# A change to a kernel

A Trainium2 kernel in raw Bass. Each change is traced through the code before it is run; then its result is given, and at the end why.

## The inputs

From the reference program:

~~~python
D_MODEL = 2048
BATCH = 1
SEQ = 256
DEPTH = 2
HEAD_DIM = 128
N_HEADS_A = D_MODEL // HEAD_DIM
N_KV_A = 4
ROT_DIM = HEAD_DIM // 4
IDX_HEADS = 16
IDX_DIM = 64
IDX_ROT = IDX_DIM // 4
TOPK_MAX = 256
N_HEADS_B = D_MODEL // HEAD_DIM
N_KV_B = 4
BLOCK_Q = 128
PLE_DIM = 256
ROPE_THETA = 500000.0
LN_EPS = 1e-5
N_A_LAYERS = DEPTH // 2
N_B_LAYERS = DEPTH - N_A_LAYERS
ALPHA = (2.0 * DEPTH) ** 0.25
BETA = (8.0 * DEPTH) ** -0.25
WIDTH_A = N_HEADS_A * HEAD_DIM
KVW_A = N_KV_A * HEAD_DIM
SPLITS_A = tuple(int(c) for c in np.cumsum([WIDTH_A, KVW_A, KVW_A, WIDTH_A, IDX_HEADS * IDX_DIM, IDX_DIM]))
COLS_A = WIDTH_A + 2 * KVW_A + WIDTH_A + IDX_HEADS * IDX_DIM + IDX_DIM + IDX_HEADS
WIDTH_B = N_HEADS_B * HEAD_DIM
KVW_B = N_KV_B * HEAD_DIM
DEPTH_2 = 1
MIX_WIDTH = D_MODEL
MLA_WIDTH = D_MODEL // 2
HGRN_WIDTH = MIX_WIDTH - MLA_WIDTH
MLA_HEADS = 8
MLA_V_DIM = MLA_WIDTH // MLA_HEADS
MLA_NOPE_DIM = 128
MLA_ROPE_DIM = 64
MLA_Q_RANK = D_MODEL // 4
N_MOD = 6
def setup_inputs(seed=0):
    out = dict(first_inputs(seed))
    for name, value in second_inputs(seed + 1).items():
        if name != "x":
            out[name + "_2"] = value
    return out
def setup_inputs(seed=0):
    import zlib
    import numpy as np
    out = dict(_drawn_inputs(seed))
    spreads = {}
    factors = {'b_mod_2': 3.718,
     'post_mix_g_2': 4.153,
     'pre_mlp_g_2': 4.052,
     'post_mlp_g_2': 4.531,
     'q_norm_g_2': 8.0,
     'kv_norm_g_2': 8.0,
     'hgrn_norm_g_2': 18.612,
     'hgrn_lb_logits_fwd_2': 4.75,
     'hgrn_lb_logits_bwd_2': 4.359}
    for name, (base, spread) in spreads.items():
        noise = np.random.default_rng([zlib.crc32(name.encode()), seed]).standard_normal(out[name].shape)
        drawn = base * np.exp(spread * noise) if base else spread * noise
        out[name] = __import__('jax').numpy.asarray(drawn.astype(out[name].dtype))
    for name, factor in factors.items():
        out[name] = (out[name] * factor).astype(out[name].dtype)
    return out
~~~

## The kernel

This version passes the check below. Parts that the changes do not touch are left out, as marked.

~~~python
from collections import defaultdict, namedtuple
from contextlib import ExitStack
import concourse.bass as bass
from concourse import mybir
F32 = mybir.dt.float32
F32R = mybir.dt.float32r
I32 = mybir.dt.int32
U8 = mybir.dt.uint8
ACT = mybir.ActivationFunctionType
ALU = mybir.AluOpType
AXX = mybir.AxisListType.X
P = 128
RB = 2
T = RB * P
D = 2048
KT = D // P
# ... lines 17 to 19 left out
GROUP = NH // NKV
# ... lines 21 to 25 left out
LN_EPS, RMS_EPS = 1e-5, 1e-6
NEG = -1e30
# ... lines 28 to 41 left out
ROUNDS = N_SEL // 8
MLA_STD_SLOT = 36
# ... lines 44 to 50 stand in the diff
    ("b_kvq", 6, (0, 3, 3, 3, 2, 2), 4, 512), ("b_gate", 4, (2, 2, 2, 2), 4, 512), ("b_out", 4, (0, 2, 2, 2), 4, 512),
    ("ple1", 4, (0, 2, 2, 2), 4, 512),
    ("c_f", 4, (0, 3, 3, 3), 4, 512), ("c_hq", 2, (3, 3), 4, 512), ("c_hi", 2, (0, 0), 4, 512), ("c_mla", 2, (0, 0), 4, 416),
# ... lines 54 to 56 left out
THREE_RAW = ("c_hi", "c_mla", "c_hg", "uq", "ukv")
BY_ROWS = ("c_hi", "c_mla", "c_hg")
# ... lines 59 to 65 stand in the diff
def plan():
    out, v, g, s, m = {}, 0, 0, 0, 0
    for n, (name, units, mods, kq, width) in enumerate(STAGES):
        nxt = STAGES[n + 1][0] if n + 1 < len(STAGES) else None
        q0, t0 = [], []
# ... lines 71 to 80 left out
PLAN = plan()
def raw_plan():
    at, slots, counts, before = 0, [], [], []
    last, n = [-1] * 4, [0] * 4
    for st in PLAN.values():
        places = range(3 if st.name in THREE_RAW else 4)
        for _ in range(4 * st.units + sum(st.mods)):
# ... lines 88 to 91 left out
            before.append(last[k])
            last[k] = at
# ... lines 94 to 105 stand in the diff
    for st in PLAN.values():
        for u in range(st.units):
# ... lines 108 to 114 left out
def quarter_at(st, u, j):
    return st.q0[u] + j + LEAD[st.mods[u]][j]
# ... lines 117 to 130 left out
class Lane:
# ... lines 132 to 134 left out
    def at(self, key="step"):
        return self.base.get(key, 0) + self.n[key]
    def did(self, ins):
        ins.then_inc(self.step, 1)
        self.n["step"] += 1
    def sync(self):
        self.eng.wait_ge(self.step, self.at())
    def link(self, ins):
        self.did(ins)
        self.sync()
    def loop(self, count, per, body, first=0):
# ... lines 146 to 176 left out
def crossed(x, half, flip=False):
    (plane, _), d = x.ap[1], 0
# ... lines 179 to 181 left out
def build(nc, d, out):
    ctx = ExitStack()
    with ctx:
# ... lines 185 to 187 left out
        def _(eng):
            sync_program(nc, eng, m, d, out)
        @block.gpsimd
        def _(eng):
            pool_program(nc, eng, m, d)
        @block.scalar
        def _(eng):
            scalar_program(nc, eng, m, d)
        @block.vector
        def _(eng):
            vector_program(nc, eng, m, d)
        @block.tensor
        def _(eng):
            tensor_program(nc, eng, m, d)
def memory(nc, ctx, d, out):
    m = Names()
    def sb(name, shape, dt=F32):
        return ctx.enter_context(nc.sbuf_tensor(name, shape, dt))
    def ps(name, shape):
        return ctx.enter_context(nc.psum_tensor(name, shape, F32))
    def sem(name):
        return ctx.enter_context(nc.semaphore(name))
    arena = nc.alloc_sbuf_tensor("arena", [P, WORDS], F32)
    base = nc.lookup_mloc(arena).addr
    def at(name, word, shape, dt=F32):
        n = 1
        for x in shape[1:]:
            n *= x
        assert word + (n // 4 if dt == U8 else n) <= WORDS, (name, word + n)
        return nc.alloc_sbuf_tensor_at(name, shape, dt, offset=base + 4 * word)
# ... lines 218 to 228 left out
    m.spare = [[at(f"w_{part}_spare_{n}", word, [P, 2048], F32R) for part, word in zip(("high", "low"), words)] for n, words in enumerate(SPARE_SLOTS)]
    m.xh, m.xl = sb("x_high", [P, KT, T], F32R), sb("x_low", [P, KT, T], F32R)
    m.const = sb("const", [P, NCONST])
    m.ident, m.ones = m.const[:, C_IDENT:C_IDENT + P], m.const[:, C_ONES:C_ONES + P]
    m.tri, m.late, m.ge = (m.const[:, c:c + P] for c in (C_TRI, C_LATE, C_GE))
    m.cond = sb("cond_row", [P, D])
    m.modc = sb("mod_columns", [P, MOD_TILES])
    m.modr = sb("mod_rows", [64, P])
# ... lines 237 to 239 left out
    m.cs = sb("cos_sin", [P, 2, RB, NROT])
    m.st = sb("stats", [P, RB, 4, 6])
    m.mv = sb("mean_var", [P, 2 * RB, 2])
# ... lines 243 to 248 stand in the diff
    m.posf = at("positions_f", 4104, [P, 2 * RB])
    m.ang = at("angles", 4112, [P, RB, NROT])
# ... lines 251 to 319 left out
    m.h_md = at("h_spans", 18432, [P, 2, 9, P], F32R)
    m.h_mask = at("h_level_masks", 22784, [P, LEVELS - 1, P], U8)
# ... lines 322 to 329 stand in the diff
    m.ur = at("u_rows", 16384, [P, 2, RB, 512])
    m.z_pg = at_raw("z_row_post", 2048 * RAW_LAST[0][1], [P, D])
# ... lines 332 to 335 left out
    m.mod_d = nc.dram_tensor("mod_row", (6 * D,), F32).ap()
    m.res_d = nc.dram_tensor("residual_kept", (T, D), F32).ap()
    m.s_landed = [sem(f"quarter_landed_{j}") for j in range(4)]
    m.s_raw_used = sem("raw_used")
    m.s_w_high = sem("w_high")
    m.s_w_used = sem("w_used")
    m.s_x_high_ready = sem("x_high_ready")
    m.s_x_low_ready = sem("x_low_ready")
    m.s_y_ready = sem("y_ready")
# ... lines 345 to 350 left out
    m.s_rows2_landed = sem("rows2_landed")
    m.s_gain_rows_landed = sem("gain_rows_landed")
# ... lines 353 to 359 left out
    m.s_brow_landed = sem("brow_landed")
# ... lines 361 to 369 left out
    m.s_om_rows = sem("mix_rows_whole")
    m.s_var_ready = sem("var_ready")
# ... lines 372 to 431 left out
    m.s_m_done = sem("m_done")
# ... lines 433 to 454 left out
    m.s_h_qc = sem("h_qc")
# ... lines 456 to 461 stand in the diff
    m.s_h_mul = sem("h_mul")
# ... lines 463 to 471 left out
    m.s_g_free = [sem(f"product_free_{b}") for b in range(2)]
# ... lines 473 to 478 stand in the diff
def gemm_turns(st, turn, tail):
# ... lines 480 to 483 left out
def mod_gains(d, first):
# ... lines 485 to 491 stand in the diff
def scores(m, c):
# ... lines 493 to 497 left out
def sync_program(nc, sp, m, d, out):
    lane = Lane(sp, m.s_pe_step)
    def load_quarter(st, u, j, src):
        at = quarter_at(st, u, j)
        if RAW_BEFORE[at] >= 0:
            sp.wait_ge(m.s_raw_used, RAW_BEFORE[at] + 5)
        k = RAW_SLOT[at]
        sp.dma_start(m.raw[:, k, 0:st.kq * st.width], src).then_inc(m.s_landed[k], 16)
    def load_tile(at, src):
        sp.wait_ge(m.s_raw_used, RAW_BEFORE[at] + 5)
        k = RAW_SLOT[at]
        sp.dma_start(m.raw[:, k, :], src).then_inc(m.s_landed[k], 16)
    def load_unit(name, u, after=()):
        st = PLAN[name]
        for j in range(4):
            load_quarter(st, u, j, d.w[name][u, j])
            tile = tile_at(st, u, j)
            if tile:
                load_tile(tile[1], d.w_mod[tile[0]])
            if (u, j) in after:
                after[u, j]()
    def gemm(name, before_tail=None, next_too=True, after=()):
        st = PLAN[name]
# ... lines 521 to 530 left out
    def bring(tile, src, s):
        sp.dma_start(tile, src).then_inc(s, 16)
# ... lines 533 to 544 left out
    bring(m.h_mask[:], d.level_masks.rearrange("p (a b) -> p a b", a=LEVELS - 1), m.s_h_consts)
    with nc.allow_non_contiguous_dma(reason="128 gains"):
# ... lines 547 to 552 stand in the diff
        sp.wait_ge(m.s_a_done, NKV)
        bring(m.res[:], d.x.rearrange(tokens, p=P), m.s_x_landed)
# ... lines 555 to 578 left out
    bring(m.res_d.rearrange(tokens, p=P), m.res[:], m.s_res_stored)
    def unit_by_unit(name):
        for u in range(1 if name == "c_f" else 0, PLAN[name].units):
            load_unit(name, u)
            if name == "c_f" and u in (1, 2):
                sp.wait_ge(m.s_w_used, 4 * PLAN["c_f"].g0 + 8)
# ... lines 585 to 587 left out
            if name == "c_f" and u == 3:
                sp.wait_ge(m.s_w_used, 4 * (PLAN["c_f"].g0 + 2) + 4)
# ... lines 590 to 596 left out
    bring(m.cond[:], rows(d.c, D), m.s_cond_landed)
    unit_by_unit("c_om")
    def x_rows():
# ... lines 600 to 613 stand in the diff
    for rb in range(RB):
# ... lines 615 to 619 left out
    lane = Lane(pool, m.s_pool_step)
# ... lines 621 to 633 left out
def scalar_program(nc, act, m, d):
    lane = Lane(act, m.s_act_step)
    def high(st, u, js=range(4), aside=None):
# ... lines 637 to 644 left out
    def high_unit(name, u, js=range(4), aside=None):
        high(PLAN[name], u, js, aside)
# ... lines 647 to 649 left out
    def mod_store(part, first, last):
        act.wait_ge(m.s_mod_row, part)
        act.dma_start(m.mod_d[P * first:P * last].rearrange("(c p) -> c p", p=P), m.modr[0:last - first, :]).then_inc(m.s_mod_stored, 16)
    def mod_bias(first, last):
        act.dma_start(m.brow[0:last - first, :], d.b_mod.rearrange("(c p) -> c p", p=P)[first:last, :]).then_inc(m.s_brow_landed, 16)
        act.wait_ge(m.s_gain_ones, 1)
        for row, gain in mod_gains(d, first):
            act.dma_start(m.grow[row:row + KT, :], gain.rearrange("(c p) -> c p", p=P)).then_inc(m.s_brow_landed, 16)
    def gemm(name, take, next_too=True, late=0, aside=None):
        st = PLAN[name]
# ... lines 660 to 702 left out
    def std(first=0, last=RB):
# ... lines 704 to 706 left out
    def row_high(items, some):
        for i in some:
            rb, c = items[i]
            n = lane.n["T"]
            act.wait_ge(m.s_t_full[n % 2], n // 2 + 1)
            act.activation(m.xh[:, 4 * c:4 * c + 4, P * rb:P * rb + P], m.t[:, n % 2, :].rearrange("p (k t) -> p k t", k=4), ACT.Copy)\
               .then_inc(m.s_x_high_ready, 1)
            lane.n["T"] += 1
# ... lines 715 to 804 left out
    def rows_in(name, between=None):
# ... lines 806 to 819 left out
    high_unit("b_kvq", 0, [2])
    high_columns(4, 2)
    high_unit("b_kvq", 0, [3])
# ... lines 823 to 829 stand in the diff
            act.activation(m.b_kt[:].rearrange("p (a k) t -> p a (k t)", a=2), m.t[:], ACT.Copy).then_inc(m.s_b_k_copied, 1)
        t = b - B_DOTS_AT
        if 0 <= t < PAIRS:
            act.wait_ge(m.s_b_z, t + 1)
            for hh, bank in enumerate((m.t[:, 1], m.u[:, 1])):
# ... lines 835 to 837 left out
                act.activation(m.b_z11[:, h:h + HD], bank[:, T:384], ACT.Copy, scale=HD ** -0.5).then_inc(m.s_b_zc, 1)
        t = b - B_DOTS_AT + 1
        if 0 <= t < PAIRS:
            act.wait_ge(m.s_b_qtp, t + 1)
            act.activation(m.b_qt[:, t % 2], m.t[:, 0, :], ACT.Copy).then_inc(m.s_b_qtc, 1)
# ... lines 843 to 875 left out
        st = PLAN["ple1"]
# ... lines 877 to 940 left out
        st, done = PLAN[name], first
# ... lines 942 to 959 left out
    def ahead_of(name):
        st = PLAN[name]
        def ahead(u, j):
# ... lines 963 to 966 left out
            elif (name, j) != ("c_hg", 3):
                high_unit(st.next, 0, [j - 1])
        return ahead
    act.wait_ge(m.s_h_consts, 64)
# ... lines 971 to 977 stand in the diff
            std(0, 2 * RB)
    by_rows("c_mla", 2, m.pm, ACT.Copy, 0, heads_slot, ahead_of("c_mla"))
    by_rows("c_hg", 4, m.pg, ACT.Silu, 0, with_norm, ahead_of("c_hg"))
    for q, bank in enumerate((m.u[:, 0], m.u[:, 1], m.g[:, 3])):
        act.wait_ge(m.s_m_pmt, q + 1)
        act.activation(m.xh[:, 2 * q:2 * q + 2, :], bank.rearrange("p (k t) -> p k t", k=2), ACT.Copy).then_inc(m.s_m_pmh, 1)
# ... lines 984 to 989 left out
    act.activation(m.mq[:].rearrange("p r h e -> p (r h) e")[:, :, NOPE + ROPE:], m.ones[:, 0:ROPE].unsqueeze(1).broadcast_to((P, RB * MH, ROPE)),
                   ACT.Copy, scale=0.0).then_inc(m.s_m_pad, 1)
# ... lines 992 to 1012 left out
    def mla_slot(n):
# ... lines 1014 to 1029 left out
        if 0 <= h < MH and odd:
# ... lines 1031 to 1033 left out
            for rb in range(RB):
                act.activation(m.m_lg[:, rb], m.t[:, 1, T * rb:T * rb + T], ACT.Exp, scale=mscale, bias=m.m_nm[:, h % 2, rb:rb + 1],
                               accum_out=m.m_sum[:, h % 2, rb:rb + 1]).then_inc(m.s_m_p, 1)
    oh, om = PLAN["c_oh"], PLAN["c_om"]
    for b in range(8):
        u, j = divmod(b, 4)
        for rb in range(RB):
            mla_slot(2 * b + rb)
        if b % 2:
            k = (b // 2) % 2
            act.wait_ge(m.s_w_used, 4 * (oh.g0 + u) + 4 + j + 1)
            act.activation(m.mix[:, :, 512 * (b // 2):512 * (b // 2) + 512], m.g[:, 2 * k:2 * k + 2, :], ACT.Copy).then_inc(m.s_g_free[k], 1)
        st, v = (oh, b + 3) if b + 3 < 8 else (om, b - 5)
# ... lines 1047 to 1049 left out
    high(om, 0, [3])
    mla_slot(18)
    mla_slot(19)
# ... lines 1053 to 1077 stand in the diff
    def squares(q, k):
        act.wait_ge(m.s_w_used, 4 * (mlp.g0 + 8 * q + k) + 8)
        lane.did(act.activation(m.ur[:, k % 2], m.g[:, 2 * (k % 2):2 * (k % 2) + 2, :], ACT.Relu))
        act.wait_ge(m.s_act_step, lane.at())
        act.activation(m.ur[:, k % 2], m.ur[:, k % 2], ACT.Square).then_inc(m.s_g_free[k % 2], 1)
    def u_high(q, k):
        for half in range(2):
            b = (mlp_t0 + half) % 2
            act.wait_ge(m.s_t_full[b], (mlp_t0 + half) // 2 + 4 * q + k + 1)
            act.activation(m.uh[:, 4 * k + 2 * half:4 * k + 2 * half + 2, :], m.t[:, b, :].rearrange("p (k t) -> p k t", k=2), ACT.Copy)\
               .then_inc(m.s_x_high_ready, 1)
# ... lines 1089 to 1107 left out
    for rb in range(RB):
        std(rb, rb + 1)
def vector_program(nc, dve, m, d):
    lane = Lane(dve, m.s_dve_step)
    stt = dve.scalar_tensor_tensor
    def low(st, u, js=range(4), aside=None):
        n = st.kq * st.width
        for j in js:
            at = quarter_at(st, u, j)
            dve.wait_ge(m.s_w_high, 4 * (st.g0 + u) + j + 1)
            hi, lo = (split_tile(m, which, st, u, j, 0, n) for which in range(2))
            dve.tensor_tensor(lo, m.raw[:, RAW_SLOT[at], 0:n], hi.bitcast(F32), ALU.subtract).then_inc(m.s_raw_used, 1)
            tile = tile_at(st, u, j)
            if tile:
                mod_tile(*tile)
            if aside:
                aside(j)
    def low_unit(name, u, js=range(4), aside=None):
        low(PLAN[name], u, js, aside)
    def mod_tile(tile, at):
        dve.wait_ge(m.s_landed[RAW_SLOT[at]], 16 * RAW_COUNT[at])
        w = m.raw[:, RAW_SLOT[at], :]
# ... lines 1130 to 1140 stand in the diff
        dve.wait_ge(m.s_w_used, 4 * (st.g0 + 2 * i + k) + 8)
    def gemm(name, take=None, next_too=True, late=0, aside=None):
        st = PLAN[name]
# ... lines 1144 to 1184 left out
        st = PLAN[name]
# ... lines 1186 to 1188 left out
    def rope(x, heads, half, rates, rb, tmp, out=None):
# ... lines 1190 to 1198 left out
    def inverse_std(first=0, last=RB):
# ... lines 1200 to 1202 left out
    def row_low(items, i):
        rb, c = items[i]
        n = lane.n["T"]
        dve.wait_ge(m.s_x_high_ready, lane.n["xh"] + 1)
        k, t = slice(4 * c, 4 * c + 4), slice(P * rb, P * rb + P)
        dve.tensor_tensor(m.xl[:, k, t], m.t[:, n % 2, :].rearrange("p (k t) -> p k t", k=4), m.xh[:, k, t].bitcast(F32), ALU.subtract)\
           .then_inc(m.s_t_free[n % 2], 1)
        lane.n["T"] += 1
        lane.n["xh"] += 1
    def spread(n_chunks):
        for rb in range(RB):
# ... lines 1214 to 1219 left out
    def row_mean_square(rb):
        mean, var = m.mv[:, rb, 0:1], m.mv[:, rb, 1:2]
        lane.link(dve.tensor_tensor(m.msq[:, rb:rb + 1], mean, mean, ALU.mult))
        stt(m.msq[:, rb:rb + 1], m.msq[:, rb:rb + 1], RMS_EPS, var, ALU.add, ALU.add).then_inc(m.s_var_ready, 1)
    def chunk(c):
        return slice(512 * c, 512 * c + 512)
# ... lines 1226 to 1260 left out
    for rb in range(RB):
# ... lines 1262 to 1266 left out
    for part in (TWO_PI_HI, TWO_PI_MID, TWO_PI_LO):
# ... lines 1268 to 1275 left out
    for rb in range(RB):
# ... lines 1277 to 1310 left out
    for rb in range(RB):
# ... lines 1312 to 1317 left out
        for lg, first, last in ((lg0, 0, P), (lg1, P, 384)):
# ... lines 1319 to 1326 left out
    def head_low(bank, h):
        xl, xh = (x[:, bass.ds(h, 1), :].rearrange("p k t -> p (k t)") for x in (m.xl, m.xh))
        return dve.tensor_tensor(xl, m.t[:, bank, T:2 * T], xh.bitcast(F32), ALU.subtract)
    def group_low(c, high_ready, done):
        dve.wait_ge(high_ready, c + 1)
        xl, xh = (x[:, GROUP * c:GROUP * c + GROUP, :].rearrange("p (a k) t -> p a (k t)", a=2) for x in (m.xl, m.xh))
# ... lines 1333 to 1355 left out
    def norm_and_embed(name_out, name_ple, layer):
        def add(st, i, k):
# ... lines 1358 to 1367 left out
        gemm(name_out, add, late=2)
# ... lines 1369 to 1379 left out
        def whole(rb):
            x = m.res[:, rb, chunk(3)]
            if rb == 0:
                dve.wait_ge(m.s_first_rows, 1 + layer)
                lane.link(stt(x, x, ALPHA, m.g[:, 2, :], ALU.mult, ALU.add))
            else:
                product_done(st_out, 1, 1)
                stt(x, x, ALPHA, m.g[:, 3, :], ALU.mult, ALU.add).then_inc(m.s_g_free[1], 1)
                dve.wait_ge(m.s_g_free[1], st_out.s0 // 2 + 3)
            lane.link(dve.bn_stats(m.st[:, rb, 3, :], x))
            lane.link(dve.bn_aggr(m.mv[:, rb, :], m.st[:, rb, 0:4, :]))
            dve.tensor_scalar(m.msq[:, rb:rb + 1], m.mv[:, rb, 1:2], LN_EPS, None, ALU.add).then_inc(m.s_var_ready, 1)
            if rb == 0:
                dve.wait_ge(m.s_rows_landed, 32 * (layer + 1))
            centred(rb, 0)
            inverse_std(rb, rb + 1)
            shifted(rb, 0)
# ... lines 1397 to 1484 left out
    def normed(x, gain, shift, out, following):
        def scaled(c):
            for rb in range(RB):
                lane.did(stt(out[:, rb, chunk(c)], x[:, rb, chunk(c)], m.rstd[:, rb:rb + 1], gain[:, chunk(c)], ALU.mult, ALU.mult))
            lane.sync()
            o = out[:, :, chunk(c)]
            dve.tensor_tensor(o, o, shift[:, chunk(c)].unsqueeze(1).broadcast_to((P, RB, 512)), ALU.add).then_inc(m.s_y_ready, 1)
            lane.n["y"] += 1
# ... lines 1493 to 1526 left out
    def forget(st, i, k):
        def bound(dr):
            dve.wait_ge(m.s_h_rows, 32 * (dr + 1))
            b = m.h_l0[:, dr, 0]
            dve.tensor_tensor(b, b, m.h_l0[:, dr, 1], ALU.subtract).then_inc(m.s_h_lb, 1)
# ... lines 1532 to 1541 left out
    low_unit("c_hq", 0, [3])
    def last_forget(st, i, k):
        if k == 0:
# ... lines 1545 to 1551 stand in the diff
        lf = m.h_lf[:].rearrange("p r (a c) -> p a r c", a=2)[:, :, :, HD * h:HD * h + HD]
        for dr in range(2):
            ins = dve.tensor_tensor(m.h_lfl[:, dr], lf[:, dr], m.h_lfh[:, dr].bitcast(F32), ALU.subtract)
# ... lines 1555 to 1557 left out
    def decayed(h, group):
        dve.wait_ge(m.s_h_ex, 4 * h + 2 * group + 2)
        for l in range(4):
            half = P >> (4 * group + l)
# ... lines 1562 to 1665 left out
    for rb in range(RB):
# ... lines 1667 to 1684 left out
    for rb in range(RB):
# ... lines 1686 to 1692 left out
    def mla_slot(n):
# ... lines 1694 to 1708 left out
        if 0 <= h - 2 < MH and not odd:
# ... lines 1710 to 1715 stand in the diff
        mla_slot(2 * b)
# ... lines 1717 to 1720 left out
    def add_mix(b):
        k = b % 2
        dve.wait_ge(m.s_w_used, 4 * om.g0 + 4 + b + 1)
# ... lines 1724 to 1743 stand in the diff
    for k in range(2):
        dve.wait_ge(m.s_g_free[k], om.s0 // 2 + 1)
# ... lines 1746 to 1748 left out
    mla_slot(19)
# ... lines 1750 to 1823 stand in the diff
    def hidden_low(q, k):
        for half in range(2):
            b = (t0 + half) % 2
            dve.wait_ge(m.s_x_high_ready, x0 + 8 * q + 2 * k + half + 1)
            s = slice(4 * k + 2 * half, 4 * k + 2 * half + 2)
            dve.tensor_tensor(m.ul[:, s, :], m.t[:, b, :].rearrange("p (k t) -> p k t", k=2), m.uh[:, s, :].bitcast(F32), ALU.subtract)\
               .then_inc(m.s_t_free[b], 1)
    def hidden_quarter(q, last):
        for k in range(8):
# ... lines 1833 to 1842 left out
            if k < 7 or not last:
# ... lines 1844 to 1850 stand in the diff
                    return
                dve.wait_ge(m.s_w_used, 4 * (mlp.g0 + 8 * q + k) + 8)
# ... lines 1853 to 1856 left out
                if last:
                    dve.wait_ge(m.s_g_free[k % 2], mlp.s0 // 2 + 4 * q + k // 2 + 2)
# ... lines 1859 to 1865 left out
    for rb in range(RB):
# ... lines 1867 to 1880 left out
def tensor_program(nc, pe, m, d):
    lane = Lane(pe, m.s_pe_step)
    def quarter(st, u, j, pair, x0, first, last, xh=m.xh, xl=m.xl, middle=None):
# ... lines 1884 to 1895 left out
    def half(st, u, j, bank, rb, x0, first, last, between=None, xh=m.xh, xl=m.xl):
        for kk in range(st.kq):
            if between and kk in between:
                between[kk]()
            hi, lo = (split_tile(m, which, st, u, j, st.width * kk, st.width * kk + st.width) for which in range(2))
            for n, (x, w) in enumerate(((xh, hi), (xh, lo), (xl, hi))):
                ins = pe.matmul(bank[:, 0:st.width], x[:, x0 + kk, P * rb:P * rb + P], w,
                                start=first and kk == 0 and n == 0, stop=last and kk == st.kq - 1 and n == 2)
        return ins
    def unit(st, u, half_s, pair, xh=m.xh, xl=m.xl, aside=None):
# ... lines 1906 to 1911 left out
        def last(st, u, half_s, pair, aside, xh=m.xh, xl=m.xl):
# ... lines 1913 to 1926 left out
    def gemm(name, after=None, first=None, aside=None, last=None):
        st = PLAN[name]
        def pair(i, first=None):
# ... lines 1930 to 1940 left out
    def mod_turn(first, last):
        n = last - first
        pe.transpose(m.u[0:n, 0, 0:P], m.modc[:, first:last], m.ident).then_inc(m.s_mod_turned, 1)
# ... lines 1944 to 1949 left out
        for kt in range(2):
# ... lines 1951 to 1988 left out
    def rows_arriving(x, items, turns, first=(0, 2), kept_rows=False):
        n, y = None, None
        def turn(i):
            rb, c = items[i]
            pe.wait_ge(m.s_y_ready, y + i + 1)
            b = bank_for_columns()
            for kt in range(4):
                ins = pe.transpose(m.t[:, b, P * kt:P * kt + P], x[:, rb, 512 * c + P * kt:512 * c + P * kt + P], m.ident)
            ins.then_inc(m.s_t_full[b], 1)
        def begin():
            nonlocal n, y
            n, y = lane.n["T"], lane.n["y"]
            turn(0)
        def go(st):
            if n is None:
                begin()
            if not kept_rows:
                pe.wait_ge(m.s_g_free[0], st.s0 // 2 + 1)
            for i, (rb, c) in enumerate(items):
                if kept_rows and (rb, c) == (1, 0):
                    pe.wait_ge(m.s_g_free[0], st.s0 // 2 + 1)
                pe.wait_ge(m.s_t_free[(n + i) % 2], (n + i) // 2 + 2)
                pe.wait_ge(m.s_raw_used, quarter_at(st, 0, c) + 5)
                between = {at: (lambda: turn(nth)) for at, nth in [turns[i]]} if i in turns else None
                ins = half(st, 0, c, m.g[:, rb], rb, 4 * c, c == 0, c == 3, between)
                if (1 - rb, c) in items[:i]:
                    ins.then_inc(m.s_w_used, 1)
            lane.n["y"] += len(items)
        return {first[0]: begin, first[1]: lambda: turn(1)}, go
# ... lines 2018 to 2089 left out
        for n, (lg, first) in enumerate(((lg0, 0), (lg1, 0), (lg1, P))):
# ... lines 2091 to 2135 left out
    def norm_and_embed(name_out, name_ple, layer, first, last=None):
        between, go = rows_arriving(m.res, ROWS_THREE, TURNS_AHEAD)
# ... lines 2138 to 2183 left out
    def later_sums(c):
        pe.wait_ge(m.s_b_spr, 2 * c + 2)
        first, second = m.b_sp[c], m.b_sp2[c]
# ... lines 2187 to 2214 left out
    between, go = rows_arriving(m.c_h, ROWS_THREE, TURNS_AHEAD_C, (1, 3))
    norm_and_embed("b_out", "ple1", 1, groups_arriving(m.s_b_done, lambda: b_columns(3)), row_by_row(between, 3))
    gemm("c_f", None, go)
# ... lines 2218 to 2224 stand in the diff
    pe.wait_ge(m.s_g_free[0], (hq.s0 + hq.units) // 2 + 1)
    def spans(h, group, dr, banks):
# ... lines 2227 to 2308 left out
        st = PLAN[name]
# ... lines 2310 to 2327 left out
        for kt in range(2):
# ... lines 2329 to 2332 left out
    for rb in range(RB):
# ... lines 2334 to 2342 left out
    for st, x0 in ((uq, 0), (ukv, 4)):
# ... lines 2344 to 2403 left out
    oh, om = PLAN["c_oh"], PLAN["c_om"]
    for b in range(8):
        u, j = divmod(b, 4)
        k = (b // 2) % 2
        if b % 2 == 0:
            pe.wait_ge(m.s_g_free[k], (oh.s0 + b // 2) // 2 + 1)
        pe.wait_ge(m.s_raw_used, quarter_at(oh, u, j) + 5)
        for rb in range(RB):
            ins = half(oh, u, j, m.g[:, 2 * k + rb], rb, 8 + 4 * (b % 2), b % 2 == 0, b % 2 == 1)
            if rb:
# ... lines 2414 to 2439 stand in the diff
        for half in range(2):
            b = (t0 + half) % 2
            pe.wait_ge(m.s_t_free[b], (t0 + half) // 2 + 4 * q + k + 1)
            blocks(b, lambda kt, rb: m.ur[:, k % 2, rb, T * half + P * kt:T * half + P * kt + P])
    def hidden_quarter(q, first=None, last=False):
        for k in range(8):
# ... lines 2446 to 2448 left out
            elif k == 4:
                pe.wait_ge(m.s_g_free[0], mlp.s0 // 2 + 4 * q + 3)
                for j in range(4):
                    if j == 2:
                        hidden_columns(q, 3)
                    for half in range(2):
                        pe.wait_ge(m.s_t_free[(t0 + half) % 2], (t0 + half) // 2 + 4 * q + j + 2)
# ... lines 2456 to 2466 left out
def shape_constants():
# ... lines 2468 to 2474 stand in the diff
    tau, spans = s, np.zeros((P, 2, 9, P))
# ... lines 2476 to 2479 left out
    def level(l):
        half = P >> l
# ... lines 2482 to 2491 left out
def packed(inputs):
# ... lines 2493 to 2517 left out
    out["x_t"] = x.T.reshape(KT, P, T).transpose(1, 0, 2)
# ... lines 2519 to 2525 stand in the diff
def program(nc, arrays):
    import numpy as np
# ... lines 2528 to 2534 left out
    d.positions = a["positions"]
    d.positions_2 = a["positions_2"]
    d.w = {name: a[f"w_{name}"] for name in PLAN}
    d.ln_g = a["ln_g"]
    d.ln_b = a["ln_b"]
# ... lines 2540 to 2542 left out
    d.w_mod = a["w_mod"].rearrange("(n p) k -> n p k", p=P)
# ... lines 2544 to 2550 stand in the diff
    d.hgrn_g = a["hgrn_norm_g_2"][0]
# ... lines 2552 to 2568 left out
~~~

## The check

Each version is built for the chip and then run in the instruction-level simulator with its race detector on. The run must end, and the outputs must be finite and agree with the reference within bounds. A version can fail by a data race, a semaphore race, a deadlock, NaN or inf, wrong values, a read of memory that it has not written, or a refusal by the build. The simulator fills memory that was never written with NaN and refuses most reads of bytes that still belong to an earlier tile. The race detector takes semaphore waits and drains, with what follows from them, as order. Queue order serves between TensorE's matmuls and transposes, except in the row-tile case below; on another engine it does not order a compute instruction's write after an earlier compute instruction's read, whatever the distance. It also counts as data races, when nothing orders them, two engines on one PSUM bank and 32-partition quadrant, reads included; two matmuls from different row tiles of one tiling mode into one bank and quadrant; and two Pool instructions in which different Q7 cores both read or both write the same 16 partitions, the cores being counted from each operand's start partition. A wait on an engine's compute instruction covers its earlier compute instructions. Most reads of SBUF or PSUM bytes last written under another tensor's name are refused, padding included.

## Change 1, to the kernel above

~~~diff
--- before.py
+++ after.py
@@ -44,7 +44,7 @@
 MLA_FIRST_SLOT = 1
 C_IDENT, C_ONES, C_TRI, C_LATE, C_GE, C_ROT = 0, 128, 256, 384, 512, 640
 C_PLUS = C_ROT
-NCONST = C_PLUS + 2
+NCONST = C_PLUS + 1
 STAGES = [
     ("a_idx", 4, (0, 0, 0, 0), 4, 276), ("a_qkv", 6, (2, 2, 2, 2, 2, 2), 4, 512), ("a_gate", 4, (2, 2, 2, 2), 4, 512),
     ("a_out", 4, (0, 2, 2, 2), 4, 512), ("ple0", 4, (0, 2, 2, 2), 4, 512),
@@ -59,7 +59,7 @@
 PRODUCTS = {"uq": 4, "ukv": 4, "c_oh": 4, "c_om": 8}
 LEAD = {0: (0, 0, 0, 0, 0), 2: (0, 0, 1, 1, 2), 3: (0, 0, 1, 2, 3)}
 MOD_TILES = 6 * D // P
-MODS_FIRST, MODS_MIXER, MODS_LAST = 32, 80, 96
+MODS_FIRST, MODS_GATE, MODS_MIXER, MODS_LAST = 32, 48, 80, 96
 Stage = namedtuple("Stage", "name units mods kq width q0 t0 g0 s0 next")
 class Names:
     pass
@@ -94,12 +94,14 @@
             at += 1
     return slots, counts, before, sorted((last[k], k) for k in range(4))
 RAW_SLOT, RAW_COUNT, RAW_BEFORE, RAW_LAST = raw_plan()
-SPARE_SLOTS = ((18432, 20480), (13312, 15360), (8192, 6144))
+SPARE_SLOTS = ((18432, 20480), (13312, 15360), (8192, 6144), (8192, 14336), (12288, 16384))
 def slots_for(name, u, j):
     out = name in ("a_out", "b_out") and (u, j) >= (0, 3)
-    spare = (out or name in ("ple0", "b_kvq", "ple1") or (name == "c_f" and u < 2),
+    mixer_end = (name == "c_om" and (u, j) >= (1, 1)) or (name == "mlp" and u == 0)
+    spare = (out or name in ("ple0", "b_kvq", "ple1", "c_om") or (name == "c_f" and u < 2) or mixer_end,
              out or (name in ("ple0", "ple1") and u == 0),
-             name == "c_f" and (0, 1) <= (u, j) < (2, 0))
+             name == "c_f" and (0, 1) <= (u, j) < (2, 0),
+             mixer_end, mixer_end)
     return [k for k in range(RING)] + [RING + n for n, free in enumerate(spare) if free]
 def ring_plan():
     slots, before, last = [], [], [-1] * (RING + len(SPARE_SLOTS))
@@ -243,6 +245,8 @@
     m.rstd = sb("rstd", [P, 2 * RB])
     m.msq = sb("mean_square", [P, 2 * RB])
     m.x_sq = sb("x_square_sums", [P, RB, 4])
+    m.m_sq = sb("mix_square_sums", [P, RB, 4])
+    m.mcol = sb("mlp_norm_columns", [P, 3 * KT])
     m.dummy = sb("credit_word", [P, 1])
     m.res = at("residual", 0, [P, RB, D])
     m.posi = at("positions_i", 4096, [P, 2 * RB], I32)
@@ -322,8 +326,8 @@
     m.h_ng = at("h_norm_g", 23008, [P, 1])
     m.mix = at("mix", 4096, [P, RB, D])
     m.x_pg = at("x_row_post", 10240, [P, D])
-    m.x_g1 = at("x_row_gain", 12288, [P, D])
-    m.x_sh = at("x_row_shift", 16384, [P, D])
+    m.h_cols = at("mlp_normed_columns", 22528, [P, 2, 512])
+    m.mix_sq = at("mix_squares", 23552, [P, 2, 512])
     m.y = at("mlp_sum", 4096, [P, RB, D])
     m.uh = at("u_high", 8192, [P, KT, T], F32R)
     m.ul = at("u_low", 12288, [P, KT, T], F32R)
@@ -456,6 +460,10 @@
     m.s_h_kc = sem("h_kc")
     m.s_h_k1 = sem("h_keys")
     m.s_x_sq = sem("x_squares")
+    m.s_mix_added = sem("mix_added")
+    m.s_mix_sq = sem("mix_squares_summed")
+    m.s_mcol_landed = sem("mlp_columns_landed")
+    m.s_mcol = sem("mlp_columns")
     m.s_x_added = sem("x_added")
     m.s_h_d = sem("h_d")
     m.s_h_ex = sem("h_ex")
@@ -473,6 +481,7 @@
     m.s_t_full = [sem(f"transposed_full_{b}") for b in range(2)]
     m.s_t_free = [sem(f"transposed_free_{b}") for b in range(2)]
     return m
+ROWS_FOUR = ((0, 0), (0, 1), (0, 2), (0, 3), (1, 0), (1, 1), (1, 2), (1, 3))
 ROWS_THREE = ((0, 0), (0, 1), (0, 2), (1, 0), (1, 1), (1, 2), (0, 3), (1, 3))
 TURNS_AHEAD = {0: (1, 2), 2: (1, 3), 3: (1, 4), 4: (0, 5), 5: (0, 6), 6: (1, 7)}
 TURNS_AHEAD_C = {**TURNS_AHEAD, 2: (2, 3)}
@@ -485,7 +494,7 @@
     if first == 0:
         return [(KT, d.pre_mix_g)]
     if first == MODS_FIRST:
-        return [(0, d.post_mix_g), (2 * KT, d.pre_mlp_g)]
+        return [(0, d.post_mix_g)]
     return [(0, d.post_mlp_g)]
 def rows(ap, n):
     return ap.rearrange("(o n) -> o n", o=1).broadcast_to((P, n))
@@ -547,6 +556,7 @@
         bring(m.h_ng[:], d.hgrn_g.rearrange("(p o) -> p o", o=1), m.s_h_consts)
     bring(m.m_rg[:, 0:QRANK], rows(d.q_norm_g, QRANK), m.s_h_consts)
     bring(m.m_rg[:, QRANK:], rows(d.kv_norm_g, KVRANK), m.s_h_consts)
+    bring(m.mcol[:], d.mlp_columns, m.s_mcol_landed)
     for name in ("a_qkv", "a_gate"):
         gemm(name)
     def x_rows_in():
@@ -600,14 +610,11 @@
         sp.wait_ge(m.s_m_done, MH + 2)
         sp.wait_ge(m.s_mod_stored, 48)
         bring(m.x_pg[:], rows(m.mod_d[2 * D:3 * D], D), m.s_gain_rows_landed)
-        bring(m.x_g1[:], rows(m.mod_d[4 * D:5 * D], D), m.s_gain_rows_landed)
         sp.wait_ge(m.s_res_stored, 16)
         bring(m.res[:], m.res_d.rearrange(tokens, p=P), m.s_res2_landed)
-        bring(m.x_sh[:], rows(m.mod_d[3 * D:4 * D], D), m.s_rows2_landed)
-    x_rows()
     mlp = PLAN["mlp"]
     for u in range(mlp.units):
-        load_unit("mlp", u)
+        load_unit("mlp", u, {(0, 1): x_rows})
     sp.wait_ge(m.s_raw_used, RAW_LAST[0][0] + 5)
     sp.wait_ge(m.s_mod_stored, 64)
     bring(m.z_pg[:], rows(m.mod_d[5 * D:6 * D], D), m.s_rows2_landed)
@@ -823,7 +830,7 @@
     high_columns(8, 4)
     gemm("b_kvq", keep(m.pb, 0))
     mod_store(1, 0, MODS_FIRST)
-    mod_bias(MODS_FIRST, MODS_MIXER)
+    mod_bias(MODS_FIRST, MODS_GATE)
     def scores_aside(b):
         if b == B_KEYS_AT:
             act.wait_ge(m.s_b_k_t, 1)
@@ -971,7 +978,7 @@
     log_f_high(0)
     high_unit("c_hi", 0, [2])
     by_rows("c_hi", 0, m.pv, ACT.Copy, 0, heads_slot, ahead_of("c_hi"))
-    mod_store(2, MODS_FIRST, MODS_MIXER)
+    mod_store(2, MODS_FIRST, MODS_GATE)
     def with_norm(n):
         heads_slot(n)
         if n == MLA_STD_SLOT:
@@ -1053,25 +1060,52 @@
     high(om, 1, [0])
     mla_slot(20)
     high(om, 1, [1, 2, 3])
+    high_unit("mlp", 0, [0])
     mod_bias(MODS_MIXER, MODS_LAST)
     act.wait_ge(m.s_cond_landed, 32)
     act.activation(m.cond[:], m.cond[:], ACT.Silu).then_inc(m.s_cond_ready, 1)
-    high_unit("mlp", 0, [0])
+    high_unit("mlp", 0, [1])
+    def mix_squares(rb, c):
+        if rb == 0:
+            act.wait_ge(m.s_mix_added, c + 1)
+        else:
+            act.wait_ge(m.s_g_free[c % 2], (om.s0 + 4 + c) // 2 + 2)
+        if 4 * rb + c >= 2:
+            act.wait_ge(m.s_mix_sq, 4 * rb + c - 1)
+        act.activation(m.mix_sq[:, c % 2], m.mix[:, rb, 512 * c:512 * c + 512], ACT.Square, accum_out=m.m_sq[:, rb, c:c + 1]).then_inc(m.s_mix_sq, 1)
+    def row_columns(i):
+        rb, c = ROWS_FOUR[i]
+        n = lane.n["T"]
+        act.wait_ge(m.s_t_full[n % 2], n // 2 + 1)
+        for kt in range(4):
+            k = 4 * c + kt
+            lane.did(act.activation(m.h_cols[:, n % 2, P * kt:P * kt + P], m.t[:, n % 2, P * kt:P * kt + P], ACT.Identity,
+                                    scale=m.mcol[:, KT + k:KT + k + 1], bias=m.mcol[:, k:k + 1]))
+        lane.sync()
+        act.activation(m.xh[:, 4 * c:4 * c + 4, P * rb:P * rb + P], m.h_cols[:, n % 2, :].rearrange("p (k t) -> p k t", k=4), ACT.Copy)\
+           .then_inc(m.s_x_high_ready, 1)
+        lane.n["T"] += 1
     def whole(rb):
         std(rb, rb + 1)
         for c in range(4):
             act.wait_ge(m.s_x_added, 4 * rb + c + 1)
             act.activation(m.mix[:, rb, 512 * c:512 * c + 512], m.res[:, rb, 512 * c:512 * c + 512], ACT.Square, accum_out=m.x_sq[:, rb, c:c + 1]).then_inc(m.s_x_sq, 1)
         std(rb, rb + 1)
+    for c in range(4):
+        mix_squares(0, c)
     whole(0)
-    high_unit("mlp", 0, [1])
-    row_high(ROWS_THREE, [0, 1])
+    mix_squares(1, 0)
+    mix_squares(1, 1)
+    act.wait_ge(m.s_mcol, 1)
+    row_columns(0)
     high_unit("mlp", 0, [2])
-    row_high(ROWS_THREE, [2])
+    mix_squares(1, 2)
+    row_columns(1)
+    mix_squares(1, 3)
+    high_unit("mlp", 0, [3])
     whole(1)
-    row_high(ROWS_THREE, [3, 4])
-    high_unit("mlp", 0, [3])
-    row_high(ROWS_THREE, [5, 6, 7])
+    for i in range(2, 8):
+        row_columns(i)
     mlp = PLAN["mlp"]
     def mlp_high(q, k, js=range(4)):
         high(mlp, 8 * q + k, js)
@@ -1130,11 +1164,11 @@
         stt(w, w, 1.0, m.cond[:], ALU.mult, ALU.mult, accum_out=m.modc[:, tile:tile + 1]).then_inc(m.s_raw_used, 1)
     def mod_rows(part, first, last):
         dve.wait_ge(m.s_mod_turned, part)
-        dve.wait_ge(m.s_brow_landed, 16 * (2, 5, 7)[part - 1])
+        dve.wait_ge(m.s_brow_landed, 16 * (2, 4, 6)[part - 1])
         dve.wait_ge(m.s_mod_stored, 16 * part)
         n = last - first
         lane.link(dve.tensor_tensor(m.modr[0:n, :], m.u[0:n, 0, 0:P], m.brow[0:n, :], ALU.add))
-        plus = m.const[0:n, C_PLUS + part - 1:C_PLUS + part] if part < 3 else 0.0
+        plus = m.const[0:n, C_PLUS + part - 1:C_PLUS + part] if part == 1 else 0.0
         lane.link(stt(m.modr[0:n, :], m.modr[0:n, :], plus, m.grow[0:n, :], ALU.add, ALU.mult))
         dve.memset(m.grow[:], 1.0).then_inc(m.s_mod_row, 1)
     def product_done(st, i, k):
@@ -1545,7 +1579,7 @@
             dve.wait_ge(m.s_h_fr, 3)
             forget_gates(3)
     gemm("c_hq", last_forget, late=2)
-    mod_rows(2, MODS_FIRST, MODS_MIXER)
+    mod_rows(2, MODS_FIRST, MODS_GATE)
     dve.wait_ge(m.s_h_consts, 64)
     def log_f_low(h):
         dve.wait_ge(m.s_h_lfh, h + 1)
@@ -1710,6 +1744,9 @@
             c = h - 2
             dve.wait_ge(m.s_m_xh, c + 1)
             dve.tensor_tensor(m.xl[:, c, :], m.u[:, 1, T:2 * T], m.xh[:, c, :].bitcast(F32), ALU.subtract).then_inc(m.s_m_done, 1)
+    dve.wait_ge(m.s_mcol_landed, 16)
+    lane.link(dve.tensor_tensor(m.mcol[:, 0:2 * KT], m.mcol[:, 0:2 * KT], m.modc[:, MODS_GATE:MODS_MIXER], ALU.add))
+    stt(m.mcol[:, KT:2 * KT], m.mcol[:, KT:2 * KT], 1.0, m.mcol[:, 2 * KT:3 * KT], ALU.add, ALU.mult).then_inc(m.s_mcol, 1)
     oh, om = PLAN["c_oh"], PLAN["c_om"]
     low(oh, 0, [1, 2])
     for b in range(8):
@@ -1724,20 +1761,15 @@
         x = m.mix[:, :, chunk(b % 4)]
         dve.tensor_tensor(x, x, m.g[:, 2 * k:2 * k + 2, :], ALU.add).then_inc(m.s_g_free[k], 1)
         dve.wait_ge(m.s_g_free[k], (om.s0 + b) // 2 + 2)
-        if b >= 4:
-            for rb in range(RB):
-                lane.did(dve.bn_stats(m.st[:, rb, b % 4, :], m.mix[:, rb, chunk(b % 4)]))
     def add_row(b, rb):
         k, c = b % 2, b % 4
         x = m.mix[:, rb, chunk(c)]
         if rb == 0:
-            dve.wait_ge(m.s_om_rows, b - 5)
-            lane.link(dve.tensor_tensor(x, x, m.g[:, 2 * k, :], ALU.add))
+            dve.wait_ge(m.s_om_rows, c + 1)
+            dve.tensor_tensor(x, x, m.g[:, 2 * k, :], ALU.add).then_inc(m.s_mix_added, 1)
         else:
             dve.wait_ge(m.s_w_used, 4 * om.g0 + 4 + b + 1)
             dve.tensor_tensor(x, x, m.g[:, 2 * k + 1, :], ALU.add).then_inc(m.s_g_free[k], 1)
-            dve.wait_ge(m.s_g_free[k], (om.s0 + b) // 2 + 2)
-        lane.did(dve.bn_stats(m.st[:, rb, c, :], x))
     mla_slot(16)
     low(om, 0, [2])
     mla_slot(17)
@@ -1750,74 +1782,82 @@
     add_mix(1)
     low(om, 1, [0])
     mla_slot(20)
+    low(om, 1, [1])
     add_mix(2)
-    low(om, 1, [1])
+    low(om, 1, [2])
+    low(om, 1, [3])
     add_mix(3)
-    low(om, 1, [2])
-    add_mix(4)
-    low(om, 1, [3])
-    add_mix(5)
-    def mix_gain(c):
-        x = m.mix[:, :, chunk(c)]
-        lane.did(dve.tensor_tensor(x, x, m.x_pg[:, chunk(c)].unsqueeze(1).broadcast_to((P, RB, 512)), ALU.mult))
-    def mix_gain_row(rb, c):
+    low_unit("mlp", 0, [0])
+    def mix_gain(rb, c):
+        dve.wait_ge(m.s_mix_sq, 4 * rb + c + 1)
         x = m.mix[:, rb, chunk(c)]
         lane.did(dve.tensor_tensor(x, x, m.x_pg[:, chunk(c)], ALU.mult))
-    def whole(rb, between=None):
-        lane.sync()
-        lane.link(dve.bn_aggr(m.mv[:, rb, :], m.st[:, rb, 0:4, :]))
-        row_mean_square(rb)
-        for c in (2, 3):
-            mix_gain_row(rb, c)
+    def mean_of(sums, rb):
+        lane.link(dve.tensor_reduce(m.msq[:, rb:rb + 1], sums[:, rb, :], AXX, ALU.add))
+        dve.tensor_scalar(m.msq[:, rb:rb + 1], m.msq[:, rb:rb + 1], 1.0 / D, RMS_EPS, ALU.mult, ALU.add).then_inc(m.s_var_ready, 1)
+    def whole(rb):
+        dve.wait_ge(m.s_mix_sq, 4 * rb + 4)
+        mean_of(m.m_sq, rb)
+        mix_gain(rb, 3)
         inverse_std(rb, rb + 1)
-        if between:
-            between()
         for c in range(4):
             x = m.res[:, rb, chunk(c)]
             stt(x, m.mix[:, rb, chunk(c)], m.rstd[:, rb:rb + 1], x, ALU.mult, ALU.add).then_inc(m.s_x_added, 1)
     def second(rb):
         dve.wait_ge(m.s_x_sq, 4 * rb + 4)
-        lane.link(dve.tensor_reduce(m.msq[:, rb:rb + 1], m.x_sq[:, rb, :], AXX, ALU.add))
-        dve.tensor_scalar(m.msq[:, rb:rb + 1], m.msq[:, rb:rb + 1], 1.0 / D, RMS_EPS, ALU.mult, ALU.add).then_inc(m.s_var_ready, 1)
+        mean_of(m.x_sq, rb)
         inverse_std(rb, rb + 1)
-    def mlp_normed(rb, c):
-        o = m.mix[:, rb, chunk(c)]
-        lane.link(stt(o, m.res[:, rb, chunk(c)], m.rstd[:, rb:rb + 1], m.x_g1[:, chunk(c)], ALU.mult, ALU.mult))
-        dve.tensor_tensor(o, o, m.x_sh[:, chunk(c)], ALU.add).then_inc(m.s_y_ready, 1)
+    def scaled(rb, c):
+        dve.tensor_scalar(m.mix[:, rb, chunk(c)], m.res[:, rb, chunk(c)], m.rstd[:, rb:rb + 1], None, ALU.mult).then_inc(m.s_y_ready, 1)
         lane.n["y"] += 1
-    dve.wait_ge(m.s_gain_rows_landed, 32)
-    lane.sync()
-    mix_gain(0)
+    def columns_low(i):
+        rb, c = ROWS_FOUR[i]
+        n = lane.n["T"]
+        dve.wait_ge(m.s_x_high_ready, lane.n["xh"] + 1)
+        k, t = slice(4 * c, 4 * c + 4), slice(P * rb, P * rb + P)
+        dve.tensor_tensor(m.xl[:, k, t], m.h_cols[:, n % 2, :].rearrange("p (k t) -> p k t", k=4), m.xh[:, k, t].bitcast(F32), ALU.subtract)\
+           .then_inc(m.s_t_free[n % 2], 1)
+        lane.n["T"] += 1
+        lane.n["xh"] += 1
+    add_row(4, 0)
+    low_unit("mlp", 0, [1])
+    add_row(5, 0)
+    dve.wait_ge(m.s_gain_rows_landed, 16)
+    mix_gain(0, 0)
     add_row(6, 0)
-    mix_gain(1)
+    mix_gain(0, 1)
     add_row(7, 0)
+    mix_gain(0, 2)
     dve.wait_ge(m.s_res2_landed, 16)
+    add_row(4, 1)
     whole(0)
+    add_row(5, 1)
+    second(0)
+    scaled(0, 0)
+    mix_gain(1, 0)
     add_row(6, 1)
-    second(0)
-    dve.wait_ge(m.s_rows2_landed, 48)
-    mlp_normed(0, 0)
-    low_unit("mlp", 0, [0])
-    row_low(ROWS_THREE, 0)
-    mlp_normed(0, 1)
-    low_unit("mlp", 0, [1])
-    row_low(ROWS_THREE, 1)
-    mlp_normed(0, 2)
+    mix_gain(1, 1)
+    scaled(0, 1)
+    columns_low(0)
+    low_unit("mlp", 0, [2])
+    mix_gain(1, 2)
     add_row(7, 1)
-    whole(1, lambda: row_low(ROWS_THREE, 2))
-    low_unit("mlp", 0, [2])
+    scaled(0, 2)
+    columns_low(1)
+    whole(1)
+    low_unit("mlp", 0, [3])
+    columns_low(2)
     second(1)
-    mlp_normed(1, 0)
-    mlp_normed(1, 1)
-    row_low(ROWS_THREE, 3)
-    mlp_normed(1, 2)
-    row_low(ROWS_THREE, 4)
-    mlp_normed(0, 3)
-    row_low(ROWS_THREE, 5)
-    low_unit("mlp", 0, [3])
-    row_low(ROWS_THREE, 6)
-    mlp_normed(1, 3)
-    row_low(ROWS_THREE, 7)
+    scaled(0, 3)
+    scaled(1, 0)
+    columns_low(3)
+    scaled(1, 1)
+    columns_low(4)
+    scaled(1, 2)
+    columns_low(5)
+    scaled(1, 3)
+    columns_low(6)
+    columns_low(7)
     mlp = PLAN["mlp"]
     dve.wait_ge(m.s_cond_ready, 2)
     t0, x0 = lane.n["T"], lane.n["xh"]
@@ -1844,7 +1884,7 @@
                 low(mlp, 8 * q + k + 1, [3])
             if k >= 4:
                 if last and k == 7:
-                    dve.wait_ge(m.s_rows2_landed, 64)
+                    dve.wait_ge(m.s_rows2_landed, 48)
                     lane.sync()
                     for c in range(3):
                         gain_chunk(c)
@@ -2218,7 +2258,7 @@
     gemm("c_hq")
     pe.wait_ge(m.s_ple_free, 9)
     pe.wait_ge(m.s_raw_used, PLAN["c_hi"].q0[0] + 4)
-    mod_turn(MODS_FIRST, MODS_MIXER)
+    mod_turn(MODS_FIRST, MODS_GATE)
     pe.wait_ge(m.s_h_md, 2)
     columns_split()
     hq = PLAN["c_hq"]
@@ -2414,26 +2454,30 @@
                 ins.then_inc(m.s_w_used, 1)
             mla_slot(2 * b + rb)
     rest = list(range(16, MLA_FIRST_SLOT + 2 * MH + 4))
-    for b in range(6):
-        u, j = divmod(b, 4)
+    for j in range(4):
         k = j % 2
-        pe.wait_ge(m.s_g_free[k], (om.s0 + b) // 2 + 1)
+        pe.wait_ge(m.s_g_free[k], (om.s0 + j) // 2 + 1)
         if j == 0:
-            pe.wait_ge(m.s_m_done, 4 + 4 * u + 2)
-        pe.wait_ge(m.s_raw_used, quarter_at(om, u, j) + 5)
+            pe.wait_ge(m.s_m_done, 4 + 2)
+        pe.wait_ge(m.s_raw_used, quarter_at(om, 0, j) + 5)
         for rb in range(RB):
-            ins = half(om, u, j, m.g[:, 2 * k + rb], rb, 4 * u, True, True)
+            ins = half(om, 0, j, m.g[:, 2 * k + rb], rb, 0, True, True)
             if rb:
                 ins.then_inc(m.s_w_used, 1)
             if rest:
                 mla_slot(rest.pop(0))
+    mlp = PLAN["mlp"]
+    between, first = rows_arriving(m.mix, ROWS_FOUR, {i: ((1, 3)[i] if i < 2 else 3 if i == 3 else 2, i + 1) for i in range(7)}, kept_rows=True)
+    pe.wait_ge(m.s_m_done, 4 + 4 + 2)
     for rb in range(RB):
-        for j in range(2, 4):
-            pe.wait_ge(m.s_g_free[j % 2], (om.s0 + 4 + j) // 2 + 1)
+        for j in range(4):
+            if rb or j < 2:
+                pe.wait_ge(m.s_g_free[j % 2], (om.s0 + 4 + j) // 2 + 1)
+            else:
+                pe.wait_ge(m.s_mix_added, j - 1)
             pe.wait_ge(m.s_raw_used, quarter_at(om, 1, j) + 5)
-            half(om, 1, j, m.g[:, 2 * (j % 2) + rb], rb, 4, True, True).then_inc(m.s_w_used if rb else m.s_om_rows, 1)
-    mlp = PLAN["mlp"]
-    _, first = rows_arriving(m.mix, ROWS_THREE, {i: ((1, 3)[i] if i < 2 else 2, i + 1) for i in range(7)}, kept_rows=True)
+            early = {2: between[0]} if (rb, j) == (1, 3) else None
+            half(om, 1, j, m.g[:, 2 * (j % 2) + rb], rb, 4, True, True, early).then_inc(m.s_w_used if rb else m.s_om_rows, 1)
     t0 = lane.n["T"] + 8
     def hidden_columns(q, k):
         pe.wait_ge(m.s_g_free[k % 2], mlp.s0 // 2 + 4 * q + k // 2 + 2)
@@ -2468,7 +2512,7 @@
     import numpy as np
     i = np.arange(P)
     s, t = i[:, None], i[None, :]
-    const = np.concatenate([np.eye(P), np.ones((P, P)), np.where(t <= s, 0.0, NEG), np.where(s < t, 0.0, NEG), s >= t, s // KT == 1, s // KT == 2], axis=1)
+    const = np.concatenate([np.eye(P), np.ones((P, P)), np.where(t <= s, 0.0, NEG), np.where(s < t, 0.0, NEG), s >= t, s // KT == 1], axis=1)
     def inverse(base, half):
         return 1.0 / np.float32(base) ** (np.arange(half, dtype=np.float32) / np.float32(half))
     rates = np.tile(np.concatenate([inverse(500000.0, ROT_A), inverse(500000.0, ROT_I), inverse(10000.0, ROT_M)]), (P, 1))
@@ -2519,7 +2563,8 @@
     out["p_t"] = inputs["p"][:, 0].transpose(0, 2, 1).reshape(2, 2, P, T).transpose(0, 2, 1, 3)
     out["w_ple"] = inputs["w_ple"].reshape(2, 2, P, D).transpose(0, 2, 1, 3)
     out["w_mod"] = inputs["w_mod_2"][0].T
-    kept = ("x", "positions", "positions_2", "ln_g", "ln_b", "c_2", "b_mod_2", "pre_mix_g_2", "post_mix_g_2", "pre_mlp_g_2",
+    out["mlp_columns"] = np.concatenate([inputs["b_mod_2"][0].reshape(MOD_TILES, P)[MODS_GATE:MODS_MIXER], inputs["pre_mlp_g_2"][0].reshape(KT, P)]).T
+    kept = ("x", "positions", "positions_2", "ln_g", "ln_b", "c_2", "b_mod_2", "pre_mix_g_2", "post_mix_g_2",
             "post_mlp_g_2", "q_norm_g_2", "kv_norm_g_2", "hgrn_norm_g_2", "hgrn_lb_logits_fwd_2", "hgrn_lb_logits_bwd_2")
     out.update({name: inputs[name] for name in kept})
     return {name: np.ascontiguousarray(w) for name, w in out.items()}
@@ -2544,7 +2589,7 @@
     d.b_mod = a["b_mod_2"][0]
     d.pre_mix_g = a["pre_mix_g_2"][0]
     d.post_mix_g = a["post_mix_g_2"][0]
-    d.pre_mlp_g = a["pre_mlp_g_2"][0]
+    d.mlp_columns = a["mlp_columns"]
     d.post_mlp_g = a["post_mlp_g_2"][0]
     d.q_norm_g = a["q_norm_g_2"][0]
     d.kv_norm_g = a["kv_norm_g_2"][0]
~~~

### Trace

1. Hunks in order.
   - `NCONST` drops by one column.
   - `MODS_GATE` = 48 is added.
   - Spare slots 3 (words 8192, 14336) and 4 (12288, 16384) are added. `c_om` and `mlp` unit 0 gain spares.
   - New `m_sq`, `mcol`, `h_cols`, `mix_sq`; `x_g1` and `x_sh` go. Four semaphores and `ROWS_FOUR` are added.
   - `mod_gains`, `mod_bias`, `mod_store` and `mod_turn` shrink to tiles 32..48.
   - The sync queue loads `mcol`, and `x_rows` moves after `mlp` (0,1).
   - ScalarE gains `mix_squares` and `row_columns`.
   - VectorE computes `mcol`, `scaled`, `columns_low` and a new order.
   - TensorE runs all of `c_om` unit 1 row by row and calls `between[0]` inside (1,3).
   - Host constants and `mlp_columns` change.

2. Modulation values. Tiles 32..47 are the gate, 48..63 the shift, 64..79 the scale. `mlp_columns` has 32 bias columns and 16 gain columns, 48 = 3*KT. Adding `modc[:, 48:80]` to columns 0..31, then `(x + 1) * gain` on 16..31, gives shift in 0..15 and scale in 16..31. `row_columns` uses `KT + k` as scale and `k` as bias, which matches. The wait on `s_mcol_landed` covers the DMA. Earlier, VectorE's `mod_rows(2, ...)` waits for `s_mod_turned`, after TensorE's wait on `s_raw_used`, which orders the `modc` tile writes. Values close.

3. Counts of rows. `s_brow_landed` gets two DMAs per part: 2, 4, 6, as the new tuple says. `s_gain_rows_landed` is 16 for `x_pg` alone. `s_rows2_landed` loses one DMA, so 64 becomes 48. The one remaining plus column is `s // KT == 1`, rows 16..31 of part 1. Part 2 uses 0.0 and 16 rows. `x_pg` reads words 2D..3D, exactly tiles 32..47, behind `s_mod_stored` 48. These agree.

4. Does the row-by-row product overrun a PSUM bank? For rb 0, j = 0, 1 wait on `s_g_free` from `add_mix(2)` and `add_mix(3)`. j = 2 reuses bank 0 and waits `s_mix_added` >= 1, raised by `add_row(4, 0)`; j = 3 waits 2. For rb 1, j = 2 waits for the increment of `add_row(4, 1)`. `add_row(b, 0)` waits `s_om_rows` c + 1 = 1..4. `add_row(4, 1)` waits `4 * om.g0 + 9`, the first count after unit 0. No overlap.

5. Square scratch. `mix_squares` number i uses buffer i % 2 and waits `s_mix_sq` >= i - 1 from i = 2, so i - 2 has finished. `mix_gain` waits i + 1 before overwriting the mix. For rb 1 ScalarE waits `(om.s0 + 4 + c) // 2 + 2`, the count reached by `add_row(4 + c, 1)`. Closed.

6. Could `row_columns` overwrite operands of `c_om`? Item (0,1) writes `xh[:, 4:8, 0:128]`. It needs `scaled(0, 1)`, which follows `whole(0)`, which needs all four rb 0 products. Rows of rb 1 follow `whole(1)`. Closed.

7. Do the new spare slots hit live MLA data? Lines 251 to 319 and the ring chooser are left out, so that placement cannot be decided here. `uh`, `ul` and `ur` are written after mlp unit 0 is counted in `s_w_used`, so the far end is closed.

8. Does `between[0]` inside `half(om, 1, 3, ...)` block? Its `begin` waits for `scaled(0, 0)`. VectorE reaches that after `add_row(5, 1)` and `second(0)`, neither of which needs product (1,3) of rb 1. ScalarE's `whole(0)` precedes `mix_squares(1, 0)`. So this call progresses.

9. What does calling `begin` early do to the trace-time counters? `begin` sets `n, y = lane.n["T"], lane.n["y"]` and runs `turn(0)`, which calls `b = bank_for_columns()`. That function's body is left out. Its calls take no argument, yet eight turns must alternate banks to match the readers' `n % 2`, and `go` waits `s_t_free[(n + i) % 2]`. `go` advances only `lane.n["y"]`. The printed users therefore require each `turn` to advance `lane.n["T"]`. `half` is plain Python, so `between[kk]()` runs while (rb, j) = (1, 3) is traced.

10. The next statement after that loop is the unchanged `t0 = lane.n["T"] + 8`. Let T0 be the value before any mlp turn. In the old code `begin` ran later, inside `go`, so `t0` was T0 + 8. Now turn 0 has run already and `t0` is T0 + 9. VectorE takes `t0, x0 = lane.n["T"], ...` after eight `columns_low`, which is T0 + 8. ScalarE likewise performs eight `row_columns`. TensorE disagrees with both readers by one.

11. First use with T0 = 0 as a relative count. The right start is 8: half 0 goes to bank 0 and half 1 to bank 1. TensorE has 9. In `hidden_columns(0, 0)`, half 0 uses bank 1 and waits `s_t_free[1]` >= 9 // 2 + 1 = 5, met by the last row chunk. It fills bank 1. Half 1 uses bank 0 and waits `s_t_free[0]` >= 10 // 2 + 1 = 6. Only 5 has been reached, and the sixth must come from `hidden_low` half 0. That needs `u_high(0, 0)` half 0, which waits for the next `s_t_full[0]`. TensorE has not filled bank 0.

12. Does an odd T0 escape? Take T0 = 1: the right start is 9, with bank 1 first. TensorE has 10: half 0 fills bank 0 after waiting for 6, which is met. Half 1 wants bank 1 free to 11 // 2 + 1 = 6, where only 5 has arrived. The reader of half 0 waits for bank 1 to fill. The circle is the same, with no dependence on timing.

13. Other queues. ScalarE stands at `u_high`, VectorE waits for `s_x_high_ready`, and TensorE waits for `s_t_free`. All three are in-order in issuing their waits, and nothing outside raises these counters.

14. Weighing. Constants, row counts, PSUM reuse and squares close. The spare regions stay undecided because their lines are missing. The off-by-one of TensorE's `t0` follows from the moved `begin` and holds for either parity, so the forecast is a hang at the first hidden-column transposes of the MLP.

Verdict before the run: it deadlocks (chance of passing: 9 in 100).

### Result

The version deadlocked.

~~~text
DeadlockException: Deadlock detected!
simulate(): machine quiescent with 29 timeline(s) still parked — deadlock:
  core 0 I-13189: parked on SemWait { wait: SyncWait { sync_type: semaphore, id: 249, ant_name: Some("transposed_free_0"), wait_mode: sem_ge_imm, wait_value: Some(21), wait_reg: None }, receive_overhead_ns: 12 }
  core 0 I-16657: parked on SemWait { wait: SyncWait { sync_type: semaphore, id: 96, ant_name: Some("barrier_Pool_Activation_PE_DVE_SP_gather"), wait_mode: sem_ge_imm, wait_value: Some(4), wait_reg: None }, receive_overhead_ns: 8 }
  core 0 I-2759: parked on SemWait { wait: SyncWait { sync_type: semaphore, id: 139, ant_name: Some("var_ready"), wait_mode: sem_ge_imm, wait_value: Some(11), wait_reg: None }, receive_overhead_ns: 8 }
[cut]
~~~

## Trying a fix

The cut message shows one timeline waiting for `transposed_free_0` >= 21 and another for `var_ready` >= 11. The queue names are not printed. ScalarE's `whole(1)` ends in a second `std(1, 2)`, and only then come `row_columns(2)` and later items. That `std` needs the `var_ready` increment of `second(1)`. The change put `columns_low(2)` before `second(1)` on VectorE, and it waits for the `s_x_high_ready` of `row_columns(2)`: a circle. TensorE's `go` waits for item 2 at (n + 2) // 2 + 2, which is 21 with a likely n of 36. Step 11's wait would be 24, so the run had not reached it. VectorE must run `second(1)` first; ScalarE's order can then stay. Steps 9 and 10's early `begin` remains a likely second fault, so `t0` must be taken before it.

~~~diff
--- before.py
+++ after.py
@@ -1847,6 +1847,6 @@
     whole(1)
     low_unit("mlp", 0, [3])
+    second(1)
     columns_low(2)
-    second(1)
     scaled(0, 3)
     scaled(1, 0)
@@ -2469,4 +2469,5 @@
     mlp = PLAN["mlp"]
     between, first = rows_arriving(m.mix, ROWS_FOUR, {i: ((1, 3)[i] if i < 2 else 3 if i == 3 else 2, i + 1) for i in range(7)}, kept_rows=True)
+    t0 = lane.n["T"] + 8
     pe.wait_ge(m.s_m_done, 4 + 4 + 2)
     for rb in range(RB):
@@ -2479,5 +2480,4 @@
             early = {2: between[0]} if (rb, j) == (1, 3) else None
             half(om, 1, j, m.g[:, 2 * (j % 2) + rb], rb, 4, True, True, early).then_inc(m.s_w_used if rb else m.s_om_rows, 1)
-    t0 = lane.n["T"] + 8
     def hidden_columns(q, k):
         pe.wait_ge(m.s_g_free[k % 2], mlp.s0 // 2 + 4 * q + k // 2 + 2)
~~~

`second(1)` needs only the squares and the last `std` of ScalarE's `whole(1)`, so both queues then reach item 2. `scaled` still follows `ROWS_FOUR`, and each later turn finds its row and bank ready. Taking `t0` before `begin` makes it agree with both readers after eight items. The swap adds no count and no space. The remaining risks are the undecided spare slots over left-out tensors, and any race or wrong value that the hang hid. Chance of passing: 72 in 100.

The patched version passed the check.

The pass confirms that the patched orders complete with right values; the patched version was not run on a chip. The swap cures the circle, and gives up only the lowering of item 2 ahead of `second(1)`. "VectorE must run `second(1)` first" is too strong: ScalarE could instead issue `row_columns(2)` before the last `std` of `whole(1)`. The `t0` hunk, not tested alone, rests on the left-out `bank_for_columns`, as does the guessed n.

## Why change 1 failed

The rule that decides the case: a wait holds all later work on its in-order queue. It comes from the code and from the Trainium skill's pages on the engines, which call ScalarE and VectorE strict FIFO.

The old kernel was protected: ScalarE issued `row_high(ROWS_THREE, [2])` before `whole(1)`, and VectorE issued `second(1)` before `row_low(ROWS_THREE, 3)`. A chip would hang too.

The trace in hindsight. The forecast of a deadlock was right, but by a wrong cause. No step compared ScalarE's `whole(1)` with VectorE's `columns_low(2)` and `second(1)`. Step 13 is false in "ScalarE stands at `u_high`"; it never gets there. Step 14 is false in "a hang at the first hidden-column transposes of the MLP"; the run stops earlier, among the eight row chunks.

The arithmetic of steps 10 to 12 recounts correctly, but rests on the left-out `bank_for_columns`, assumed to advance `lane.n["T"]`. That is likely a second fault, hidden behind the first and not run alone. The patched version does not have it: `t0` is now taken before `between[0]` is traced. Step 7 rested on left-out lines; the pass in the simulator found no clash there.

To carry over. When a change reorders per-row work on two in-order engines, write both issue orders side by side and check that every handshake pair (here `row_columns(2)`/`columns_low(2)` and `second(1)`/the last `std` of `whole(1)`) occurs in a compatible order. When a call is moved earlier at trace time, also check counters sampled after it.
